# A change to a kernel

A Trainium2 kernel in raw Bass. Each change is traced through the code before it is run; then its result is given, and at the end why.

## The inputs

From the reference program:

~~~python
D_MODEL = 1024
BATCH = 1
SEQ = 512
DEPTH = 2
N_MEM = 256
NORM_EPS = 1e-6
A_HEAD_DIM = 64
A_WIDTH = D_MODEL // 2
A_HEADS = A_WIDTH // A_HEAD_DIM
A_DECAY_LORA = 64
A_ICLR_LORA = 64
A_GATE_LORA = 128
A_COLS = 3 * A_WIDTH + A_DECAY_LORA + A_ICLR_LORA + A_GATE_LORA
A_GN_EPS = 64e-5
B_HEAD_DIM = 64
B_WIDTH = D_MODEL // 2
B_HEADS = B_WIDTH // B_HEAD_DIM
B_COLS = 4 * B_WIDTH
RET_CHUNK = 128
ROPE_BASE = 10000.0
HYB_COLS = A_COLS + B_COLS
C_HEAD_DIM = 64
C_V_DIM = 2 * C_HEAD_DIM
C_HEADS = D_MODEL // C_V_DIM
Q_BLOCK = 128
REL_BUCKETS = 32
REL_MAX_DIST = 128
X_HEADS = 4
X_HEAD_DIM = D_MODEL // X_HEADS
D_FF = 4 * D_MODEL
N_EVEN = (DEPTH + 1) // 2
N_ODD = DEPTH // 2
MEM_LEN = 256
EPS = 1e-6
NEG_INF = -1e30
FORCE_SCORE = 1e4
POOL_WIDTH = D_MODEL // 2
POOL_WINDOWS = (2, 4, 8, 16)
POOL_GROUPS = len(POOL_WINDOWS)
POOL_GROUP_DIM = POOL_WIDTH // POOL_GROUPS
DN_WIDTH = D_MODEL - POOL_WIDTH
DN_HEAD_DIM = 128
DN_HEADS = DN_WIDTH // DN_HEAD_DIM
def setup_inputs(seed=0):
    out = dict(first_inputs(seed))
    for name, value in second_inputs(seed + 1).items():
        if name != "x":
            out[name + "_2"] = value
    return out
def setup_inputs(seed=0):
    import zlib
    import numpy as np
    out = dict(_drawn_inputs(seed))
    spreads = {}
    factors = {'mem_norm_w': 8.0,
     'norm_cross_w': 8.0,
     'rwkv_w2': 5.689,
     'rwkv_ln_w': 6.351,
     'rwkv_ln_b': 4.937,
     'ret_ln_w': 5.169,
     'diff_lq1': 5.17,
     'diff_lq2': 8.0,
     'diff_ln_w': 6.114,
     'a_o_norm_2': 3.269,
     'c_ln_2': 3.265,
     'c_pe_k_2': 8.0,
     'c_pe_v_2': 2.906,
     'xa_ln_2': 8.0,
     'xa_mem_ln_2': 6.455}
    for name, (base, spread) in spreads.items():
        noise = np.random.default_rng([zlib.crc32(name.encode()), seed]).standard_normal(out[name].shape)
        drawn = base * np.exp(spread * noise) if base else spread * noise
        out[name] = jnp.asarray(drawn.astype(out[name].dtype))
    for name, factor in factors.items():
        out[name] = (out[name] * factor).astype(out[name].dtype)
    return out
~~~

## The kernel

This version passes the check below. Parts that the changes do not touch are left out, as marked.

~~~python
from contextlib import ExitStack, contextmanager
from functools import partial
import math
import numpy as np
import concourse.bass as bass
from concourse import mybir
F32 = mybir.dt.float32
F32R = mybir.dt.float32r
ACT = mybir.ActivationFunctionType
ALU = mybir.AluOpType
AX = mybir.AxisListType
P = 128
D = 1024
T = 512
M = 256
KD = D // P
NT = T // P
# ... lines 18 to 20 left out
EPS = 1e-6
GN_EPS = 64e-5
CH = 64
# ... lines 24 to 27 left out
NSA_HEADS, NSA_GROUPS, HD = 16, 4, 64
CMP_LEN, CMP_STRIDE = 32, 16
N_CMP = T // CMP_STRIDE - 1
# ... lines 31 to 73 left out
        for _, _, _, nk, _, _, padded in blocks:
# ... lines 75 to 83 left out
    out, at = {}, 0
# ... lines 85 to 92 left out
    row, col = (i % CH)[:, None], np.arange(CH)[None, :]
# ... lines 94 to 100 left out
    inv = (np.float32(10000.0) ** (-np.arange(0, 64, 2, dtype=np.float32) / np.float32(64)))
# ... lines 102 to 143 left out
        self.sem, self.total, self.base = sem, 0, 0
    def up(self, n=1, times=1):
        self.total += n * times
        return n
    def at(self, n):
        return self.base + n
# ... lines 150 to 153 left out
        self.where, _ = place_blocks(weight_plan())
        self.blocks = [b for stage_blocks in self.where.values() for b in stage_blocks]
        self.vec_at, nvec = vector_plan()
        sb = lambda name, shape, dt=F32: ctx.enter_context(nc.sbuf_tensor(name, shape, dt))
        self.ps = ctx.enter_context(nc.psum_tensor("ps", [P, 8, 512], F32))
# ... lines 159 to 166 left out
        self.ident = self.masks[:, 0, :]
        self.ones = self.masks[:, 1, :]
        self.head_ones = self.masks[:, 2, :]
        self.before = self.tri[:, 0, :]
# ... lines 171 to 183 left out
    def v(self, name, col=0):
        at = self.vec_at[name][0] + col
        return self.vec[:, at:at + 1]
    @contextmanager
    def memory(self):
        with ExitStack() as ctx:
            def sb(name, shape, dt=F32):
                self.uses[name] = self.uses.get(name, 0) + 1
                name = name if self.uses[name] == 1 else f"{name}_{self.uses[name]}"
                return ctx.enter_context(self.nc.sbuf_tensor(name, shape, dt))
            yield sb
    def begin(self, name):
        s = self.counter(name)
        s.base = s.total
        return s
    @contextmanager
    def stage(self, *names):
        signals = [self.begin(n) for n in names]
        with self.nc.Block() as block:
            yield (block, *signals)
    def link(self, eng, ins, done):
        ins.then_inc(done.sem, done.up())
        eng.wait_ge(done.sem, done.total)
# ... lines 207 to 231 left out
def bc(ap, axis, n):
    shape = list(ap.shape)
    return ap.unsqueeze(axis).broadcast_to(shape[:axis] + [n] + shape[axis:])
# ... lines 235 to 239 left out
        for dst, name in self.loads:
# ... lines 241 to 246 left out
    for (b, _, width), form in zip(blocks, forms):
# ... lines 248 to 252 left out
    for _, _, t0, n in shapes:
# ... lines 254 to 271 left out
            def _(sp):
                side.load(sp)
            @block.gpsimd
            def _(pool):
                side.lo_parts(pool)
        @block.sync
        def _(sp):
            if tables:
                tables.issue(sp)
            for i, b in enumerate(blocks):
                c.load_ahead(sp, b[0] + 1 + RAW)
                if beside:
                    beside.sp(sp, i)
# ... lines 285 to 345 left out
        def _(act):
            work(act, c.make_hi, act_evac, act_side, late and (norm.late_roots, norm.late_row), None, beside and beside.act)
        @block.vector
        def _(dve):
            work(dve, c.make_lo, dve_evac, dve_side, late and (norm.late_sums, lambda dve: None), scale, beside and beside.dve)
class InverseRoots:
    def __init__(self, c, sums, dim, eps, col):
        self.c, self.sums, self.dim, self.eps = c, sums, dim, eps
        self.var, self.std, self.r, self.half, self.rstd = (col[:, i, :] for i in range(5))
        self.summed, self.var_ready, self.root_ready, self.step, self.ready = \
            (c.begin(n) for n in ("sum_ready", "var_ready", "root_ready", "root_step", "rstd_ready"))
    def root(self, act):
        act.wait_ge(self.var_ready.sem, self.var_ready.at(1))
        act.activation(self.std, self.var, ACT.Sqrt).then_inc(self.root_ready.sem, self.root_ready.up())
    def refine(self, dve):
        c, r, half, step = self.c, self.r, self.half, self.step
# ... lines 362 to 369 left out
    def __init__(self, c, name, sums, dim, eps, col, turn=0):
        self.c, self.sums, self.dim, self.eps, self.turn = c, sums, dim, eps, turn
        self.var, self.std, self.r, self.half, self.rstd = col
        open_signal = c.counter if turn else c.begin
        self.var_ready, self.root_ready, self.step = (open_signal(f"{name}_{part}") for part in ("var_ready", "root_ready", "root_step"))
    def variance(self, dve):
        dve.tensor_scalar(self.var, self.sums, 1.0 / self.dim, self.eps, ALU.mult, ALU.add).then_inc(self.var_ready.sem, self.var_ready.up())
    def root(self, act):
        act.wait_ge(self.var_ready.sem, self.var_ready.at(self.turn + 1))
        act.activation(self.std, self.var, ACT.Sqrt).then_inc(self.root_ready.sem, self.root_ready.up())
    def refine(self, dve):
        c = self.c
        dve.wait_ge(self.root_ready.sem, self.root_ready.at(self.turn + 1))
        c.link(dve, dve.reciprocal(self.r, self.std), self.step)
        c.link(dve, dve.scalar_tensor_tensor(self.half, self.r, -0.5, self.r, ALU.mult, ALU.mult), self.step)
        c.link(dve, dve.tensor_tensor(self.half, self.half, self.var, ALU.mult), self.step)
        c.link(dve, dve.scalar_tensor_tensor(self.rstd, self.half, 1.5, self.r, ALU.add, ALU.mult), self.step)
class Norm:
    POOL = 3
    def __init__(self, c, src, n_tok, weight, out_hi, out_lo, buf, col, source=None, row=None):
        self.late, self.row = row is not None, row
        self.c, self.src, self.weight, self.hi, self.lo, self.buf, self.source = c, src, weight, out_hi, out_lo, buf, source
        self.n_tok, self.col = n_tok, col
    def start(self):
        c = self.c
        self.roots = InverseRoots(c, c.ps[:, 4, 0:self.n_tok // P], D, EPS, self.col)
        self.landed, self.square, self.added, self.spread, self.normed, self.hi_ready, self.lo_pool, self.lo_dve = \
# ... lines 397 to 400 left out
        sem, n = (self.lo_pool, k + 1) if k < self.POOL else (self.lo_dve, k + 1 - self.POOL)
# ... lines 402 to 466 left out
    def emit(self, block, first=None):
# ... lines 468 to 470 left out
        def _(sp):
            self.load(sp)
# ... lines 473 to 482 left out
        def _(dve):
            if not self.late:
                self.add_squares(range(KD), dve)
                self.roots.refine(dve)
            self.apply(range(KD), dve)
        if not self.late:
            @block.tensor
            def _(pe):
                self.sums(pe)
                self.spread_roots(pe)
        @block.gpsimd
        def _(pool):
            if first:
                c.make_lo(pool, first[0], first[2])
            if not in_place:
                self.lo_parts(pool)
class DoubleNorm(Norm):
    def __init__(self, c, n_tok, first_weight, weight, out_hi, out_lo, buf, buf2, col, row, row1):
        super().__init__(c, c.hT, n_tok, None, out_hi, out_lo, buf, col, row=row)
        self.first_weight, self.second_weight, self.buf2, self.row1 = first_weight, weight, buf2, row1
        n = n_tok // P
        self.both = col[:, 10, 0:KD]
        self.r12, self.ratio = col[:, 11, 0:n], col[:, 12, 0:n]
# ... lines 506 to 523 left out
        for roots in self.pair:
# ... lines 525 to 569 left out
        self.c, self.src, self.hi, self.lo = c, src, hi, lo
    def wait_split(self, pe, k):
        pe.wait_ge(self.lo_ready[k % 2].sem, self.lo_ready[k % 2].at(k // 2 + 1))
    def emit(self, block, first=None):
        hi_ready, *self.lo_ready = (self.c.begin(n) for n in ("split_hi_ready", "split_lo_ready_dve", "split_lo_ready_pool"))
        @block.scalar
        def _(act):
            for k in range(KD):
                act.activation(self.hi[:, k, :], self.src[:, k, :], ACT.Copy).then_inc(hi_ready.sem, hi_ready.up())
# ... lines 579 to 584 left out
        def _(dve):
            lo_parts(dve, 0)
        @block.gpsimd
        def _(pool):
            lo_parts(pool, 1)
def mlp(c, name, weight):
    G = FF // 512
    blocks = c.where[name]
    b0, off0, _ = blocks[0]
# ... lines 594 to 599 left out
    with c.memory() as sb:
# ... lines 601 to 605 left out
        with c.stage("relu_ready", "u_ready", "u_hi_ready", "u_lo_ready", "sum_taken") as \
# ... lines 607 to 705 left out
            def _(pe):
# ... lines 707 to 727 left out
                def back(g, at, n, before):
# ... lines 729 to 749 left out
def tile_evac(dst, scale=1.0):
# ... lines 751 to 753 left out
def output_and_cross(c, sb, out_name, y, cross):
# ... lines 755 to 762 left out
    kT = sb("x_kT", [P, KD, M])
# ... lines 764 to 774 left out
    qT = y
# ... lines 776 to 779 left out
def cross_core(c, sb, qT, kT, v, o_hi, o_lo):
    Q = T // 2
    units = [(h, slice(Q * i, Q * i + Q)) for h in range(4) for i in range(2)]
    last = len(units) - 1
    prob = [sb(f"x_prob{i}", [P, 2, M]) for i in range(2)]
    probT = [sb(f"x_probT{i}", [P, NM, Q]) for i in range(2)]
    neg_max, total, inv = (sb(n, [P, 2, 2]) for n in ("x_neg_max", "x_total", "x_inv"))
    with c.stage("scores_ready", "max_ready", "exp_ready", "inv_ready", "probs_ready", "turned", "turned_taken", "o_ready",
                 "o_hi_ready", "o_lo_ready") as (block, scores, max_ready, exp_ready, inv_ready, probs, turned, turned_taken, o_ready,
                                                 o_hi_ready, o_lo_ready):
        S = lambda n: c.ps[:, n % 2, :].rearrange("p (i m) -> p i m", m=M)
# ... lines 791 to 831 left out
        def _(act):
# ... lines 833 to 840 left out
            def take_o(n):
                h, q = units[n]
                act.wait_ge(o_ready.sem, o_ready.at(n + 1))
                act.activation(o_hi[:, 2 * h:2 * h + 2, q], O(n), ACT.Copy).then_inc(o_hi_ready.sem, o_hi_ready.up())
# ... lines 845 to 857 left out
        def _(dve):
# ... lines 859 to 861 left out
            def normalise(n):
                dve.wait_ge(exp_ready.sem, exp_ready.at(n + 1))
                c.link(dve, dve.reciprocal(inv[:, n % 2, :], total[:, n % 2, :]), inv_ready)
                dve.tensor_tensor(prob[n % 2][:, :, :], prob[n % 2][:, :, :], bc(inv[:, n % 2, :], 2, M), ALU.mult) \
                   .then_inc(probs.sem, probs.up())
# ... lines 867 to 883 left out
def head_norm(c, y, n, heads, dim, eps, buf, center=False, gain=None, gate=None, out=None):
    w = P // heads
    N = n * NT * heads
    dim_ones = c.ones if heads == 1 else c.head_ones
    with c.memory() as sb, c.stage("mean_ready", "centered", "square_ready", "rstd_spread", "norm_ready", "gated") as \
            (block, mean, centered, square, spread, normed, gated):
        col = sb("head_col", [P, 5, N])
        roots = InverseRoots(c, c.ps[:, 0, 0:N], dim, eps, col)
# ... lines 892 to 914 left out
        def _(act):
            for j in range(n):
                if center:
                    act.wait_ge(centered.sem, centered.at(j + 1))
                act.activation(buf[:, j, :], y[:, j, :], ACT.Square).then_inc(square.sem, square.up())
        @block.vector
        def _(dve):
            if center:
                for j in range(n):
                    dve.wait_ge(mean.sem, mean.at(j + 1))
                    dve.scalar_tensor_tensor(y[:, j, :], c.ps[:, 4 + j, :], -1.0 / dim, y[:, j, :], ALU.mult, ALU.add) \
                       .then_inc(centered.sem, centered.up())
        @block.scalar
        def _(act):
            roots.root(act)
        @block.vector
        def _(dve):
            roots.refine(dve)
            for j in range(n):
# ... lines 934 to 940 left out
                ins.then_inc(normed.sem, normed.up())
            for j in range(n) if gate is not None else ():
                dve.wait_ge(normed.sem, normed.at(j + 1))
                dve.tensor_tensor(out[:, j, :], y[:, j, :], gate[:, j, :], ALU.mult).then_inc(gated.sem, gated.up())
def diff_mixer(c, cross):
    H, lam_init = 8, 0.8 - 0.6 * math.exp(-0.3)
    with c.memory() as sb:
        o = sb("d_o", [P, H, T])
        gain = sb("d_gain", [P, 1])
        with c.memory() as sb2:
            qT, kT = sb2("d_qT", [P, H, T]), sb2("d_kT", [P, H, T])
            v = sb2("d_v", [P, NT, D])
            bias = sb2("d_bias", [P, H, T])
            neg_lam = sb2("d_neg_lam", [P, 1])
            def evac(act, t, psum, done):
                if t < 8:
                    ins = act.activation(qT[:, t, :], psum, ACT.Copy, scale=HD ** -0.5)
                elif t < 16:
                    ins = act.activation(kT[:, t - 8, :], psum, ACT.Copy)
                else:
                    b, i = divmod(t - 16, NT)
                    ins = act.activation(v[:, i, 256 * b:256 * b + 256], psum[:, 0:256], ACT.Copy)
                ins.then_inc(done.sem, done.up())
            with c.memory() as sb3:
                x_hi, x_lo = sb3("d_x_hi", [P, KD, T], F32R), sb3("d_x_lo", [P, KD, T], F32R)
# ... lines 966 to 974 stand in the diff
    def __init__(self, c, sb, bias, neg_lam, gain, H, lam_init):
        self.c, self.bias, self.neg_lam, self.gain, self.H, self.lam_init = c, bias, neg_lam, gain, H, lam_init
        self.bucket, self.table, self.rows, self.flip = sb("d_bucket", [33, T + P]), sb("d_table", [33, H]), sb("d_rows", [H, T + P]), sb("d_flip", [P, P])
        self.lam4 = sb("d_lam4", [P, 4, HD])
        self.lam_dot, self.lam_exp = sb("d_lam_dot", [P, 2]), sb("d_lam_exp", [P, 2])
        self.row_set, self.table_landed, self.rows_ready, self.rows_copied, self.rows_stored, self.bias_landed, self.flipped, self.taken_act, \
            self.taken_dve, self.lam_prod, self.lam_dot_ready, self.lam_exp_ready, self.lam_ready = \
            (c.begin(n) for n in ("mask_row_set", "table_landed", "rows_ready", "rows_copied", "rows_stored", "bias_landed", "bias_flipped",
                                  "bias_taken_act", "bias_taken_dve", "lam_prod_ready", "lam_dot_ready", "lam_exp_ready", "lam_ready"))
    def sp(self, sp, i):
# ... lines 985 to 991 left out
        elif i == 4:
# ... lines 993 to 996 left out
            sp.dma_start(self.bias[:, :, :], mirrored).then_inc(self.bias_landed.sem, self.bias_landed.up(16))
    def pe(self, pe, i):
# ... lines 999 to 1004 left out
        elif i >= self.FLIPS and 2 * (i - self.FLIPS) < self.H:
# ... lines 1006 to 1009 left out
            else:
                pe.wait_ge(self.taken_act.sem, self.taken_act.at(h // 2))
                pe.wait_ge(self.taken_dve.sem, self.taken_dve.at(h // 2))
            for n in range(2):
                pe.matmul(c.ps[:, 6 + n, :], self.flip[:, :], self.bias[:, h + n, :], start=True, stop=True).then_inc(self.flipped.sem, self.flipped.up())
    def act(self, act, i):
# ... lines 1016 to 1023 left out
        elif i >= self.FLIPS and 2 * (i - self.FLIPS) < self.H:
            h = 2 * (i - self.FLIPS)
            act.wait_ge(self.flipped.sem, self.flipped.at(h + 1))
            act.activation(self.bias[:, h, :], c.ps[:, 6, :], ACT.Copy).then_inc(self.taken_act.sem, self.taken_act.up())
    def dve(self, dve, i):
        c = self.c
        if i == 0:
            dve.memset(self.table[32:33, :], MASKED).then_inc(self.row_set.sem, self.row_set.up())
            dve.tensor_scalar(self.gain[:, :], c.v("diff_ln_w"), 1.0 - self.lam_init, None, ALU.mult).then_inc(self.lam_ready.sem, self.lam_ready.up())
        elif i == 2:
            dve.wait_ge(self.table_landed.sem, self.table_landed.at(64))
            c.link(dve, dve.tensor_tensor(self.lam4[:, 0:4:2, :], self.lam4[:, 0:4:2, :], self.lam4[:, 1:4:2, :], ALU.mult), self.lam_prod)
            dve.tensor_reduce(self.lam_dot[:, :], self.lam4[:, 0:4:2, :], AX.X, ALU.add).then_inc(self.lam_dot_ready.sem, self.lam_dot_ready.up())
        elif i == 5:
            dve.wait_ge(self.lam_exp_ready.sem, self.lam_exp_ready.at(1))
            dve.scalar_tensor_tensor(self.neg_lam[:, :], self.lam_exp[:, 1:2], -self.lam_init, self.lam_exp[:, 0:1], ALU.add, ALU.subtract) \
               .then_inc(self.lam_ready.sem, self.lam_ready.up())
        elif i >= self.FLIPS and 2 * (i - self.FLIPS) < self.H:
# ... lines 1042 to 1057 stand in the diff
                i, h = units[n]
                if n >= 2:
                    pe.wait_ge(logits.sem, logits.at(n - 1))
                for m in range(2):
                    mm = pe.matmul(c.ps[:, 2 * (n % 2) + m, 0:P * (i + 1)], qT[64 * m:64 * m + 64, h, P * i:P * i + P],
                                   kT[64 * m:64 * m + 64, h, 0:P * (i + 1)], start=True, stop=True)
# ... lines 1064 to 1070 stand in the diff
                    mm = pe.transpose(c.ps[:, 4 + n % 2, P * k:P * k + P], prob[n % 3][:, 0, P * k:P * k + P], c.ident)
                mm.then_inc(turned.sem, turned.up())
# ... lines 1073 to 1084 stand in the diff
                if n + 2 <= last:
                    score(n + 2)
# ... lines 1087 to 1093 stand in the diff
                w, s = P * (units[n][0] + 1), n % 3
                act.wait_ge(logits.sem, logits.at(n + 1))
                for m in range(2):
                    x = prob[s][:, m, 0:w]
                    ins = act.activation(x, x, ACT.Exp, scale=-1.0, bias=neg_max[:, s, m:m + 1], accum_out=total[:, s, m:m + 1])
                ins.then_inc(exp_ready.sem, exp_ready.up())
            def take_turned(n):
                w = P * (units[n][0] + 1)
                act.wait_ge(turned.sem, turned.at(n + 1))
# ... lines 1103 to 1120 stand in the diff
                i, h = units[n]
                w, s = P * (i + 1), n % 3
                dve.wait_ge(scores.sem, scores.at(n + 1))
                if n >= 3:
                    dve.wait_ge(turned.sem, turned.at(n - 2))
                for m in range(2):
                    ins = dve.tensor_tensor_reduce(prob[s][:, m, 0:w], c.ps[:, 2 * (n % 2) + m, 0:w], bias[:, h, T - w:T], -1.0, 3.0e38,
                                                   ALU.add, ALU.min, neg_max[:, s, m:m + 1])
                ins.then_inc(logits.sem, logits.up())
# ... lines 1130 to 1145 stand in the diff
            for n in range(len(units)):
                if n + 2 <= last:
# ... lines 1148 to 1157 stand in the diff
        def _(pe):
            for p in range(NT):
                for j in range(4):
                    mm = pe.transpose(c.ps[:, p, P * j:P * j + P], src[:, j, P * p:P * p + P], c.ident)
                mm.then_inc(turned.sem, turned.up())
        @block.scalar
        def _(act):
            for p in range(NT):
                act.wait_ge(turned.sem, turned.at(p + 1))
                act.activation(dst[:, p, :], c.ps[:, p, :], ACT.Copy).then_inc(taken.sem, taken.up())
def invert(c, W, aT, t, tT, am, x, multiply, mask, units):
# ... lines 1169 to 1174 left out
    with c.stage("am_ready", "init_done", "x_done", "x_taken", "tx_done", "t_ready", "products_done", "masked") as \
            (block, am_ready, init_done, x_done, x_taken, tx_done, t_ready, done, masked):
        @block.gpsimd
        def _(pool):
            for k in range(U + steps):
                b, u = divmod(k, U)
                if b == 0:
                    pool.wait_ge(masked.sem, masked.at(u + 1))
# ... lines 1183 to 1186 left out
                pool.tensor_tensor(am[k % 2], aT[u], bc(c.tri[:, 4 + b, :], 1, W), ALU.mult).then_inc(am_ready.sem, am_ready.up())
# ... lines 1188 to 1230 left out
        def _(act):
            for s in range(steps):
                act.wait_ge(x_done.sem, x_done.at(s + 1))
                if s >= 2:
                    act.wait_ge(tx_done.sem, tx_done.at(s - 1))
                act.activation(x[s % 2], c.ps[:, s % 2, 0:CH * W].rearrange("p (i t) -> p i t", t=CH), ACT.Copy) \
                   .then_inc(x_taken.sem, x_taken.up())
# ... lines 1238 to 1257 left out
def rwkv_mixer(c, y):
    y_a = y[:, 0:4, :]
    with c.memory() as sb:
# ... lines 1261 to 1263 left out
        with c.memory() as sb2:
            x_hi, x_lo = sb2("r_x_hi", [P, KD, T], F32R), sb2("r_x_lo", [P, KD, T], F32R)
            PAD = 4
# ... lines 1267 to 1269 left out
                def _(dve):
                    dve.memset(pad[:, :, 0:1], 0.0).then_inc(edge_set.sem, edge_set.up())
# ... lines 1272 to 1299 left out
            def _(pe):
                for j in range(4):
                    pe.matmul(c.ps[:, j, :], g2[:, P * j:P * j + P], gd, start=True, stop=True).then_inc(gate_ready.sem, gate_ready.up())
# ... lines 1303 to 1314 left out
def rwkv_prepare(c, sh, r, k, v, gd, a, kk, lw, tok_b, tok_k, tok_v, chunk_decay, tables, cum, e, lora, sb):
# ... lines 1316 to 1320 left out
        def _(sp):
            head_tables.issue(sp)
# ... lines 1323 to 1338 left out
    var, std, r0, half, inv = (e_rows[:, i, :] for i in range(5))
# ... lines 1340 to 1362 left out
        def _(act):
            for j in range(4):
                act.wait_ge(kk_ready.sem, kk_ready.at(j + 1))
                act.activation(e[:, j, :], kk[:, j, :], ACT.Square).then_inc(square.sem, square.up())
            act.wait_ge(var_ready.sem, var_ready.at(1))
            act.activation(std, var, ACT.Sqrt).then_inc(root.sem, root.up())
# ... lines 1369 to 1406 left out
        def _(pe):
            for j in range(4):
                pe.wait_ge(bonus.sem, bonus.at(j + 1))
                pe.matmul(c.ps[:, j, :], c.head_ones, e[:, j, :], start=True, stop=True).then_inc(summed.sem, summed.up())
# ... lines 1411 to 1423 left out
        def _(pool):
            for j in range(4):
                pool.tensor_tensor(a[:, j, :], a[:, j, :], kk[:, j, :], ALU.mult).then_inc(ab_ready.sem, ab_ready.up())
# ... lines 1427 to 1429 left out
        def _(dve):
            dve.tensor_tensor(lw[:, :, :], k[:, :, :], e[:, :, :], ALU.mult).then_inc(step.sem, step.up())
# ... lines 1432 to 1434 left out
        def _(act):
            act.activation(e[:, :, :], cum[:, :, :], ACT.Exp, scale=-1.0).then_inc(exp_ready.sem, exp_ready.up())
        @block.vector
        def _(dve):
            dve.wait_ge(exp_ready.sem, exp_ready.at(1))
            dve.tensor_tensor(a[:, :, :], a[:, :, :], e[:, :, :], ALU.mult).then_inc(step.sem, step.up())
            dve.tensor_tensor(k[:, :, :], k[:, :, :], e[:, :, :], ALU.mult).then_inc(step.sem, step.up())
    turn(c, kk, lw)
def rwkv_chunks(c, sb, r, k, a, kk, tok_a, tok_b, tok_k, tok_v, chunk_decay, work, spare):
    H = 8
# ... lines 1445 to 1455 left out
        left, right, _, _ = kinds[n // NT]
        if n >= 2:
            pe.wait_ge(masked.sem, masked.at(n - 1))
        for h, j, rows, _ in heads:
# ... lines 1460 to 1464 left out
    def mask(dve, n, done, masked):
        dve.wait_ge(done.sem, done.at(n + 1))
        dst = kinds[n // NT][3][n % NT].rearrange("p (b i) t -> p b i t", b=2)
# ... lines 1468 to 1512 left out
        def _(dve):
            dve.memset(state[:, 0, :, :], 0.0).then_inc(state_set.sem, state_set.up())
            for p in range(NT):
                dve.wait_ge(u0_done.sem, u0_done.at(p + 1))
                dve.tensor_copy(u0[p], c.ps[:, 4 + p % 2, :]).then_inc(u0_taken.sem, u0_taken.up())
    chunks = [(n, n // 2, n % 2, halves[n % 2]) for n in range(T // CH)]
    last = len(chunks) - 1
# ... lines 1520 to 1556 left out
        def _(act):
            for n, p, i, half in chunks:
                act.wait_ge(carried_done.sem, carried_done.at(n + 1))
                act.activation(r[:, :, CH * n:CH * n + CH], c.ps[:, 4 + i, 0:4 * CH].rearrange("p (j t) -> p j t", t=CH), ACT.Copy) \
                   .then_inc(carried_taken.sem, carried_taken.up())
# ... lines 1562 to 1593 left out
        self.swapped, self.part, self.rotated, self.turned, self.kz_ready = (c.begin(n) for n in ("swapped", "sin_part", "rotated", "turned", "kz_ready"))
# ... lines 1595 to 1634 left out
def retention_mixer(c, y_b):
    H = 8
    with c.memory() as sb:
# ... lines 1638 to 1660 left out
        o, square = sb("t_o", [P, NT, T]), sb("t_square", [P, 2, T])
        state, faded = sb("t_state", [P, NT - 1, 4, P]), sb("t_faded", [P, 4, P])
        weighted = [sb(f"t_weighted{i}", [P, H, P]) for i in range(2)]
        sums, col = sb("t_sums", [P, NT, H]), sb("t_col", [P, NT, 5, H])
        heads = [(4 * (h % 2) + h // 2, h // 2, slice(64 * (h % 2), 64 * (h % 2) + 64), slice(64 * h, 64 * h + 64)) for h in range(H)]
        halves = [slice(0, 64), slice(64, 128)]
        by_head = lambda ap: ap.rearrange("p (h d) -> p h d", d=HD)
        with c.stage("scores_done", "weighted", "update_done", "faded", "state_ready", "state_set", "o_done", "square_ready", "sum_ready", "normed", "turned", "gated") as \
                (block, scores, weights_ready, update_done, fading, state_ready, state_set, o_done, square_ready, summed, normed, turned, gated):
            roots = [TokenRoots(c, "ret", sums[:, p, :], HD, EPS, [col[:, p, n, :] for n in range(5)], turn=p) for p in range(NT)]
            @block.tensor
            def _(pe):
# ... lines 1673 to 1698 left out
                def turn_back(p):
# ... lines 1700 to 1717 left out
            def _(pool):
                pool.memset(state[:, :, :, :], 0.0).then_inc(state_set.sem, state_set.up())
# ... lines 1720 to 1728 left out
            def _(dve):
# ... lines 1730 to 1750 left out
                def sum_squares(p):
                    dve.wait_ge(square_ready.sem, square_ready.at(p + 1))
                    dve.tensor_reduce(sums[:, p, :], by_head(square[:, p % 2, :]), AX.X, ALU.add).then_inc(summed.sem, summed.up())
                    dve.wait_ge(summed.sem, summed.at(p + 1))
                    roots[p].variance(dve)
                def normalise(p):
                    roots[p].refine(dve)
                    dve.tensor_tensor(by_head(o[:, p, :]), by_head(c.ps[:, 4 + p % 2, :]), bc(roots[p].rstd, 2, HD), ALU.mult).then_inc(normed.sem, normed.up())
                def gate_part(p):
                    tok = slice(P * p, P * p + P)
                    dve.wait_ge(turned.sem, turned.at(p + 1))
# ... lines 1762 to 1767 left out
                for p in range(NT):
# ... lines 1769 to 1771 left out
                    normalise(p)
                    if p + 2 < NT:
                        weigh(p + 2)
                    if p:
                        gate_part(p - 1)
                gate_part(NT - 1)
class Pooling:
    PAD = 16
# ... lines 1780 to 1786 stand in the diff
    def pe(self, pe, i):
        if i == 5:
            self.tables.wait(pe)
            for g in range(4):
                pe.wait_ge(self.x_ready.sem, self.x_ready.at(g + 1))
                pe.matmul(self.c.ps[:, 4 + g, :], self.w[:, g, :], self.x[:, g, :], start=True, stop=True).then_inc(self.done.sem, self.done.up())
    def act(self, act, i):
        if i == 6:
            for g in range(4):
                act.wait_ge(self.done.sem, self.done.at(g + 1))
                act.activation(self.x[:, g, :], self.c.ps[:, 4 + g, :], ACT.Copy, scale=self.c.v("a_pool_scale_2", g)).then_inc(self.scaled.sem, self.scaled.up())
    def dve(self, dve, i):
        c, step, PAD, taken = self.c, self.step, self.PAD, self.c.signals["linear_tile_taken"]
# ... lines 1800 to 1805 left out
        for g, (src, dst) in enumerate(((u, s1), (s1, s2), (s2, s1), (s1, s2))):
# ... lines 1807 to 1809 left out
        if i == 4:
            self.tables.wait(dve)
            for g in range(4):
# ... lines 1813 to 1816 left out
                dve.tensor_tensor(self.x[:, g, 0:PAD], self.edge[:, g, :], u[:, g, PAD:2 * PAD], ALU.subtract).then_inc(self.x_ready.sem, self.x_ready.up())
        if i in (8, 9):
            self.norm.normalise_source(dve, range(4 * (i - 8), 4 * (i - 8) + 4))
def pool_delta_mixer(c, y):
    H, W = 4, 4
    y_dn = y[:, 4:8, :]
    with c.memory() as sb:
# ... lines 1824 to 1827 left out
        with c.memory() as sb2:
            x_hi, x_lo = sb2("g_x_hi", [P, KD, T], F32R), sb2("g_x_lo", [P, KD, T], F32R)
            RING, PAD = 3, Pooling.PAD
            pad = sb2("g_pad", [P, RING, W - 1 + T])
            u, sums = sb2("p_u", [P, 4, PAD + T]), sb2("p_sums", [P, 2 * 4 * (PAD + T)])
            s1, s2 = (sums[:, 4 * (PAD + T) * n:4 * (PAD + T) * (n + 1)].rearrange("p (g t) -> p g t", g=4) for n in range(2))
            inv, edge, pool_w = sb2("p_inv", [P, 4, PAD]), sb2("p_edge", [P, 4, PAD]), sb2("p_w", [P, 4, P])
# ... lines 1835 to 1839 left out
                def _(dve):
                    dve.memset(pad[:, :, 0:W - 1], 0.0).then_inc(edge_set.sem, edge_set.up())
# ... lines 1842 to 1876 left out
        aT, attnT, t, tT = ([sb(f"g_{n}{p}", [P, H, CH])[:, :, :] for p in range(NT)] for n in ("aT", "attnT", "t", "tT"))
# ... lines 1878 to 1889 left out
        def mask(dve, n, done, masked):
            _, dst, weight = kinds[n // NT]
# ... lines 1892 to 1899 left out
def delta_prepare(c, sb, ab, q, k, v, d, d_beta, tok_w, tok_v, tok_k, chunk_decay, carry, q_root):
    H, N = 4, T // CH
# ... lines 1902 to 1905 left out
    square = sb("g_sq", [P, 2 * H, T])
# ... lines 1907 to 1910 left out
    roots = TokenRoots(c, "delta0", c.ps[:, 0, 0:32], 1, EPS, [root_cols[:, n, :] for n in range(5)])
    by_head = lambda bank: c.ps[:, bank, :].rearrange("p (m v) -> p m v", v=P)
# ... lines 1913 to 1919 left out
        def _(sp):
            sp.dma_start(pick[:, :, :], c.dram["pick_row"]).then_inc(landed.sem, landed.up(16))
            sp.dma_start(ab_consts[:, :], c.dram["delta_consts"]).then_inc(landed.sem, landed.up(16))
            sp.wait_ge(landed.sem, landed.at(32))
# ... lines 1924 to 2029 left out
        def _(pool):
            pool.wait_ge(decay_step.sem, decay_step.at(3))
            pool.tensor_tensor(d[:, :, :], d[:, :, :], bc(c.upto, 1, 4 * H), ALU.mult).then_inc(masked.sem, masked.up())
def delta_chunks(c, sb, work, q, tT, attnT, u0, wT, tok_w, tok_v, tok_k, chunk_decay, carry, q_root, o_buf, gate, y):
    H = 4
# ... lines 2035 to 2053 left out
        def _(act):
            for p in range(NT):
                act.wait_ge(w_done.sem, w_done.at(p + 1))
                act.activation(wT[:, p, :, :, :], c.ps[:, 2 + 2 * (p % 2):4 + 2 * (p % 2), 0:4 * CH].rearrange("p g (m t) -> p g m t", t=CH), ACT.Copy) \
                   .then_inc(w_taken.sem, w_taken.up())
        @block.vector
        def _(dve):
            for p in range(NT):
                dve.wait_ge(u0_done.sem, u0_done.at(p + 1))
                dve.tensor_copy(u0[:, p, :], c.ps[:, p % 2, :]).then_inc(u0_taken.sem, u0_taken.up())
    o = o_buf.rearrange("p h t -> p (h t)").rearrange("p (n v) -> p n v", v=2 * P)
    square, sums, col = sb("g_square", [P, 2, 2, P]), sb("g_sums", [P, 2 * T // CH]), sb("g_o_col", [P, 5, 2 * T // CH])
    with c.stage("ws_done", "new_ready", "delta_done", "decayed", "state_ready", "carried_done", "o_done", "carried_taken", "y_ready", "o_taken", "norm_ready",
# ... lines 2067 to 2069 left out
        last = len(chunks) - 1
# ... lines 2071 to 2073 left out
        roots = [TokenRoots(c, f"delta{b}", sums[:, by_run(b)], P, EPS, [col[:, k, by_run(b)] for k in range(5)]) for b in range(2)]
        pairs = [(hh, g) for hh in range(2) for g in range(2)]
        head = lambda hh, g: slice(P * (2 * g + hh), P * (2 * g + hh) + P)
        at = lambda hh: slice(P * hh, P * hh + P)
        own_bank = (5, 1)
        @block.tensor
        def _(pe):
            def turn_back(b):
# ... lines 2082 to 2136 left out
        def _(dve):
# ... lines 2138 to 2141 left out
            def variance(b):
                dve.wait_ge(o_taken.sem, o_taken.at(HALF_RUN * (b + 1)))
                for _ in range(2):
                    c.link(dve, dve.tensor_tensor(sums[:, by_run(b)], sums[:, by_run(b)], q_root[:, by_run(b)], ALU.mult), normed_step)
                roots[b].variance(dve)
            def normalise(b):
                roots[b].refine(dve)
                c.link(dve, dve.tensor_tensor(roots[b].rstd, roots[b].rstd, q_root[:, by_run(b)], ALU.mult), normed_step)
                part = o[:, HALF_RUN * b:HALF_RUN * (b + 1), :].rearrange("p n v -> p (n v)").rearrange("p (m v) -> p m v", v=P)
                dve.tensor_tensor(part, part, bc(roots[b].rstd, 2, P), ALU.mult).then_inc(normed.sem, normed.up())
# ... lines 2152 to 2202 left out
                def _(dve):
                    dve.memset(kvc[:, NSA_GROUPS, :], 0.0).then_inc(cleared.sem, cleared.up())
# ... lines 2205 to 2244 left out
        def _(sp):
            bias_table.issue(sp)
# ... lines 2247 to 2275 left out
        def _(dve):
            dve.wait_ge(gates_turned.sem, gates_turned.at(1))
            c.link(dve, dve.tensor_copy(gates[:, :, :], c.ps[:, 6, 0:48 * NT].rearrange("p (i g) -> p i g", g=48)), gates_ready)
            tables.wait(dve)
            for i in range(NT):
                dve.tensor_scalar(gates[:, i, 0:48:3], gates[:, i, 0:48:3], any_key[:, i:i + 1], None, ALU.mult).then_inc(gates_ready.sem, gates_ready.up())
def nsa_compressed(c, sb, q, gates, ckT, cprobT, bias, bias_table):
    H, HH = NSA_HEADS, NSA_HEADS // 2
    prob = sb("n_cprob", [P, 2, H, N_CMP])
# ... lines 2285 to 2349 left out
    units = [(j, i) for j in range(NSA_HEADS // 2) for i in range(NT)]
    last = len(units) - 1
    pieces = [(s, m) for m in range(2) for s in range(2)]
    prob = [{(s, m): slots[4 * n + 2 * m + s] for s, m in pieces} for n in range(3)]
    probT = [{(s, m): slots[12 + 4 * n + 2 * m + s] for s, m in pieces} for n in range(2)]
    neg_max, total, inv = (sb(n, [P, 3, 4]) for n in ("n_neg_max", "n_total", "n_inv"))
    at = lambda s, m: slice(2 * m + s, 2 * m + s + 1)
# ... lines 2357 to 2438 left out
            def take_o(n):
                j, i = units[n]
                act.wait_ge(o_ready.sem, o_ready.at(n + 1))
                act.activation(q[:, j, P * i:P * i + P], c.ps[:, 7, 0:P], ACT.Copy).then_inc(o_taken.sem, o_taken.up())
# ... lines 2443 to 2515 left out
        for step in steps[stop] if isinstance(stop, slice) else steps[:stop]:
# ... lines 2517 to 2519 left out
            def _(sp):
                sp.dma_start(dram["out"], c.hT[:, :, :]).then_inc(stored.sem, stored.up(16))
                sp.wait_ge(stored.sem, stored.at(16))
# ... lines 2523 to 2525 left out
        for name, layer, row, nk, col, n, padded in blocks:
# ... lines 2527 to 2576 left out
~~~

## The check

Each version is built for the chip and then run in the instruction-level simulator with its race detector on. The run must end, and the outputs must be finite and agree with the reference within bounds. A version can fail by a data race, a semaphore race, a deadlock, NaN or inf, wrong values, a read of memory that it has not written, or a refusal by the build. The simulator fills memory that was never written with NaN and refuses most reads of bytes that still belong to an earlier tile. The race detector takes semaphore waits and drains, with what follows from them, as order. Queue order serves between TensorE's matmuls and transposes, except in the row-tile case below; on another engine it does not order a compute instruction's write after an earlier compute instruction's read, whatever the distance. It also counts as data races, when nothing orders them, two engines on one PSUM bank and 32-partition quadrant, reads included; two matmuls from different row tiles of one tiling mode into one bank and quadrant; and two Pool instructions in which different Q7 cores both read or both write the same 16 partitions, the cores being counted from each operand's start partition. A wait on an engine's compute instruction covers its earlier compute instructions. Most reads of SBUF or PSUM bytes last written under another tensor's name are refused, padding included.

## Change 1, to the kernel above

~~~diff
--- before.py
+++ after.py
@@ -966,9 +966,7 @@
                 linear(c, "diff", x_hi, x_lo, T, ["T"] * 8 + ["N"] * 4, act_evac=evac,
                        norm=Norm(c, c.hT, T, lambda k: c.v("norm_mix_w", 8 + k), x_hi, x_lo, o, sb3("norm_col", [P, 5, NT]), row=sb3("norm_row", [P, T])[:, :]),
                        beside=DiffTables(c, sb3, bias, neg_lam, gain, H, lam_init))
-            diff_core(c, sb2, qT, kT, v, o, bias, neg_lam, H)
-        with c.memory() as sb2:
-            head_norm(c, o, H, 1, 128, EPS, sb2("d_sq", [P, H, T]), gain=lambda j: gain[:, :])
+            diff_core(c, sb2, qT, kT, v, o, bias, neg_lam, gain, H)
         output_and_cross(c, sb, "diff_out", o, cross)
 class DiffTables:
     FLIPS = 7
@@ -1042,16 +1040,25 @@
             h = 2 * (i - self.FLIPS) + 1
             dve.wait_ge(self.flipped.sem, self.flipped.at(h + 1))
             dve.tensor_copy(self.bias[:, h, :], c.ps[:, 7, :]).then_inc(self.taken_dve.sem, self.taken_dve.up())
-def diff_core(c, sb, qT, kT, v, o, bias, neg_lam, H):
+def diff_core(c, sb, qT, kT, v, y, bias, neg_lam, gain, H):
     units = [(i, h) for i in range(NT) for h in range(H)]
     last = len(units) - 1
     prob = [sb(f"d_prob{n}", [P, 2, T]) for n in range(3)]
     attnT = [sb(f"d_attnT{n}", [P, T]) for n in range(2)]
-    neg_max, total, inv = (sb(n, [P, 3, 2]) for n in ("d_neg_max", "d_total", "d_inv"))
-    ratio = sb("d_ratio", [P, 3, 1])
-    with c.stage("scores_ready", "logits_ready", "exp_ready", "inv_ready", "ratio_ready", "attn_ready", "attn_scaled", "turned",
-                 "turned_taken", "o_ready", "o_taken") as \
-            (block, scores, logits, exp_ready, inv_ready, ratio_ready, attn_ready, scaled, turned, turned_taken, o_ready, o_taken):
+    neg_max, total = (sb(n, [P, 3, 2]) for n in ("d_neg_max", "d_total"))
+    inv, ratio = sb("d_inv", [P, 4, 2]), sb("d_ratio", [P, 3, 1])
+    o, square = sb("d_o_tok", [P, NT, H * P]), sb("d_square", [P, H * P])
+    sums, col = sb("d_sums", [P, NT * H]), sb("d_col", [P, 5, NT * H])
+    by_head = lambda ap: ap.rearrange("p (h e) -> p h e", e=P)
+    BATCHES = (slice(0, 3 * H), slice(3 * H, 4 * H))
+    with c.stage("scores_ready", "logits_ready", "exp_ready", "inv_ready", "ratio_ready", "attn_ready", "turned",
+                 "turned_taken", "o_ready", "o_taken", "square_ready", "sum_ready", "normed", "swapped", "taken_act", "taken_dve") as \
+            (block, scores, logits, exp_ready, inv_ready, ratio_ready, attn_ready, turned, turned_taken, o_ready, o_taken, square_ready, summed,
+             normed, turned_back, back_act, back_dve):
+        roots = [TokenRoots(c, "delta0", sums[:, b], P, EPS, [col[:, k, b] for k in range(5)], turn=n) for n, b in enumerate(BATCHES)]
+        rounds = [(i, r) for i in range(NT) for r in range(2)]
+        during = 28
+        back_taken = (back_act, back_dve)
         @block.tensor
         def _(pe):
             def score(n):
@@ -1064,7 +1071,7 @@
                 mm.then_inc(scores.sem, scores.up())
             def turn_attn(n):
                 i, h = units[n]
-                pe.wait_ge(scaled.sem, scaled.at(n + 1))
+                pe.wait_ge(attn_ready.sem, attn_ready.at(n + 1))
                 if n >= 2:
                     pe.wait_ge(turned_taken.sem, turned_taken.at(n - 1))
                 for k in range(i + 1):
@@ -1073,12 +1080,24 @@
             def values(n):
                 i, h = units[n]
                 pe.wait_ge(turned_taken.sem, turned_taken.at(n + 1))
-                if n >= 2:
+                if n >= during:
+                    pe.wait_ge(back_taken[n % 2].sem, back_taken[n % 2].at((n - during) // 2 + 1))
+                elif n >= 2:
                     pe.wait_ge(o_taken.sem, o_taken.at(n - 1))
                 for k in range(i + 1):
-                    mm = pe.matmul(c.ps[:, 6 + n % 2, 0:P], v[:, k, P * h:P * h + P], attnT[n % 2][:, P * k:P * k + P],
+                    mm = pe.matmul(c.ps[:, 6 + n % 2, 0:P], attnT[n % 2][:, P * k:P * k + P], v[:, k, P * h:P * h + P],
                                    start=k == 0, stop=k == i)
                 mm.then_inc(o_ready.sem, o_ready.up())
+            def turn_back(m):
+                i, r = rounds[m]
+                pe.wait_ge(normed.sem, normed.at(i + 1))
+                if m < 6:
+                    pe.wait_ge(o_taken.sem, o_taken.at(during + m - 1))
+                else:
+                    pe.wait_ge(back_taken[m % 2].sem, back_taken[m % 2].at(m // 2))
+                for h in range(4):
+                    mm = pe.transpose(c.ps[:, 6 + m % 2, P * h:P * h + P], o[:, i, P * (4 * r + h):P * (4 * r + h) + P], c.ident)
+                mm.then_inc(turned_back.sem, turned_back.up())
             score(0)
             score(1)
             for n in range(len(units)):
@@ -1087,7 +1106,12 @@
                 turn_attn(n)
                 if n >= 1:
                     values(n - 1)
+                if n >= during:
+                    turn_back(n - during)
             values(last)
+            for m in range(last + 1 - during, len(rounds)):
+                turn_back(m)
+        back = lambda m: (y[:, 4 * rounds[m][1]:4 * rounds[m][1] + 4, P * rounds[m][0]:P * rounds[m][0] + P], c.ps[:, 6 + m % 2, :].rearrange("p (h t) -> p h t", t=P))
         @block.scalar
         def _(act):
             def exp(n):
@@ -1103,18 +1127,38 @@
                 if n >= 2:
                     act.wait_ge(o_ready.sem, o_ready.at(n - 1))
                 act.activation(attnT[n % 2][:, 0:w], c.ps[:, 4 + n % 2, 0:w], ACT.Copy).then_inc(turned_taken.sem, turned_taken.up())
+            def take_o(n):
+                i, h = units[n]
+                act.wait_ge(o_ready.sem, o_ready.at(n + 1))
+                act.activation(o[:, i, P * h:P * h + P], c.ps[:, 6 + n % 2, 0:P], ACT.Copy, scale=inv[:, n % 4, 0:1]) \
+                   .then_inc(o_taken.sem, o_taken.up())
+                if h == H - 1:
+                    if i:
+                        act.wait_ge(summed.sem, summed.at(i))
+                    act.wait_ge(o_taken.sem, o_taken.at(n + 1))
+                    act.activation(square[:, :], o[:, i, :], ACT.Square).then_inc(square_ready.sem, square_ready.up())
+            def take_back(m):
+                dst, src = back(m)
+                act.wait_ge(turned_back.sem, turned_back.at(m + 1))
+                act.activation(dst, src, ACT.Copy, scale=gain[:, :]).then_inc(back_act.sem, back_act.up())
             exp(0)
             exp(1)
             for n in range(len(units)):
                 if n + 2 <= last:
                     exp(n + 2)
                 take_turned(n)
-        @block.gpsimd
-        def _(pool):
-            for n, (i, h) in enumerate(units):
-                x = prob[n % 3][:, 0, 0:P * (i + 1)]
-                pool.wait_ge(attn_ready.sem, attn_ready.at(n + 1))
-                pool.tensor_scalar(x, x, inv[:, n % 3, 0:1], 1.0, ALU.mult, ALU.mult).then_inc(scaled.sem, scaled.up())
+                if n >= 2:
+                    take_o(n - 2)
+                if n == 26:
+                    roots[0].root(act)
+                if n >= during and n % 2 == 0:
+                    take_back(n - during)
+            take_o(last - 1)
+            take_o(last)
+            for m in range(last + 1 - during, len(rounds), 2):
+                if m == 6:
+                    roots[1].root(act)
+                take_back(m)
         @block.vector
         def _(dve):
             def logit(n):
@@ -1130,16 +1174,22 @@
             def combine(n):
                 w, s = P * (units[n][0] + 1), n % 3
                 dve.wait_ge(exp_ready.sem, exp_ready.at(n + 1))
-                if n >= 3:
-                    dve.wait_ge(scaled.sem, scaled.at(n - 2))
-                c.link(dve, dve.reciprocal(inv[:, s, :], total[:, s, :]), inv_ready)
-                c.link(dve, dve.scalar_tensor_tensor(ratio[:, s, :], total[:, s, 0:1], neg_lam[:, :], inv[:, s, 1:2], ALU.mult, ALU.mult), ratio_ready)
+                if n >= 4:
+                    dve.wait_ge(o_taken.sem, o_taken.at(n - 3))
+                c.link(dve, dve.reciprocal(inv[:, n % 4, :], total[:, s, :]), inv_ready)
+                c.link(dve, dve.scalar_tensor_tensor(ratio[:, s, :], total[:, s, 0:1], neg_lam[:, :], inv[:, n % 4, 1:2], ALU.mult, ALU.mult), ratio_ready)
                 dve.scalar_tensor_tensor(prob[s][:, 0, 0:w], prob[s][:, 1, 0:w], ratio[:, s, :], prob[s][:, 0, 0:w], ALU.mult, ALU.add) \
                    .then_inc(attn_ready.sem, attn_ready.up())
-            def take_o(n):
-                i, h = units[n]
-                dve.wait_ge(o_ready.sem, o_ready.at(n + 1))
-                dve.tensor_copy(o[:, h, P * i:P * i + P], c.ps[:, 6 + n % 2, 0:P]).then_inc(o_taken.sem, o_taken.up())
+            def sum_squares(i):
+                dve.wait_ge(square_ready.sem, square_ready.at(i + 1))
+                c.link(dve, dve.tensor_reduce(sums[:, H * i:H * i + H], by_head(square[:, :]), AX.X, ALU.add), summed)
+            def normalise(i):
+                root = col[:, 4, H * i:H * i + H]
+                dve.tensor_tensor(by_head(o[:, i, :]), by_head(o[:, i, :]), bc(root, 2, P), ALU.mult).then_inc(normed.sem, normed.up())
+            def take_back(m):
+                dst, src = back(m)
+                dve.wait_ge(turned_back.sem, turned_back.at(m + 1))
+                dve.tensor_scalar(dst, src, gain[:, :], None, ALU.mult).then_inc(back_dve.sem, back_dve.up())
             logit(0)
             logit(1)
             combine(0)
@@ -1148,10 +1198,22 @@
                     logit(n + 2)
                 if n + 1 <= last:
                     combine(n + 1)
-                if n >= 2:
-                    take_o(n - 2)
-            take_o(last - 1)
-            take_o(last)
+                if n in (10, 18, 26):
+                    sum_squares(n // 8 - 1)
+                if n == 26:
+                    roots[0].variance(dve)
+                elif n == 27:
+                    roots[0].refine(dve)
+                    for i in range(3):
+                        normalise(i)
+                if n >= during and n % 2:
+                    take_back(n - during)
+            sum_squares(3)
+            roots[1].variance(dve)
+            take_back(5)
+            roots[1].refine(dve)
+            normalise(3)
+            take_back(7)
 def turn(c, src, dst):
     with c.stage("turned", "turned_taken") as (block, turned, taken):
         @block.tensor
@@ -1780,7 +1842,7 @@
     def __init__(self, c, y_pool, u, s1, s2, inv, edge, w, norm):
         self.c, self.x, self.u, self.s1, self.s2, self.inv, self.edge, self.w, self.norm = c, y_pool, u, s1, s2, inv, edge, w, norm
         self.tables = Tables(c, "nsa_tables_landed", (inv[:, :, :], "pool_inv"), (w[:, :, :], "pool_w"))
-        self.step, self.x_ready, self.done, self.scaled = (c.begin(n) for n in ("masked", "x_ready", "y_done", "scaled"))
+        self.step, self.x_ready, self.done, self.scaled = (c.begin(n) for n in ("step", "x_ready", "y_done", "scaled"))
     def sp(self, sp, i):
         if i == 1:
             self.tables.issue(sp)
~~~

### Trace

1. The diff, hunk by hunk.
- `diff_mixer`: drops the `head_norm` scope with `d_sq`; passes `gain` and the buffer `o` (now `y`) into `diff_core`.
- Set-up: `inv` grows to 4 slots; adds `d_o_tok`, `d_square`, `d_sums`, `d_col`, signals `square_ready`, `sum_ready`, `normed`, `swapped`, `taken_act`, `taken_dve`, and two `TokenRoots` named `delta0`; drops `attn_scaled`.
- PE: `turn_attn` waits on `attn_ready`; `values` swaps its operands; `turn_back` transposes into banks 6 and 7.
- ACT: `take_o`, squares, roots, even `take_back`. The Pool block is removed.
- DVE: `combine` waits on `o_taken`; new sums, refinement, normalising, odd `take_back`.
- `Pooling`: its step signal is renamed from `masked` to `step`.

2. Does the space hold? Inside the same outer scope, the earlier `sb3` scope held `d_x_hi` and `d_x_lo` (32,768 bytes), `d_bucket` and `d_rows` (2,560 each), `d_flip` 512, `d_lam4` 1,024 and the norm row 2,048: over 41,400. `diff_core` now holds prob 12,288, attnT 4,096, o 16,384, square 4,096, and under 1,000 of small tensors: about 37,700. That fits below a peak already reached.

3. Operand swap. `pe.matmul(..., attnT[n % 2][:, P * k:P * k + P], v[:, k, P * h:P * h + P]` has keys on the partitions of both, so the output is [query, value column]. The Trainium skill's TensorE page gives `lhsT.T @ rhs`, which fits. The deferred factor `scale=inv[:, n % 4, 0:1]` is per query, which is now the partition. `combine` leaves prob0 + prob1·total0·neg_lam/total1; times 1/total0 this is the former value.

4. Are `inv` slots safe? `combine(4)` waits `o_taken.at(1)`, that is `take_o(0)`, before it rewrites slot 0; `combine(31)` waits 28, `take_o(27)`, slot 3. `take_o(n)` sees its `inv` through attn_ready, turned, turned_taken and o_ready. Slot 3 is first written by `combine(3)` before any reader. Closed.

5. Removed Pool block: which order went with it? `ratio[s]` is reused after three units; the reciprocal's `c.link` waits on DVE itself before the new ratio is written, covering the earlier reader. `prob[s]` is rewritten by `logit(n)` only after `turned.at(n - 2)`, and `turn_attn(n-3)` itself waited `attn_ready.at(n-2)`. `total[s]` is rewritten by `exp(n)` behind `logits`, which DVE raises after that same wait. `neg_max[s]` follows the same chain.

6. Banks 6 and 7 near the end. PE order on bank 6: values 26, back 0, values 28, back 2, values 30, back 4, back 6. On bank 7: values 27, back 1, values 29, back 3, values 31, back 5, back 7.
- back 0 waits `o_taken.at(27)`, `take_o(26)`; values 28 waits `back_act` 1, which is `take_back(0)`.
- back 2 waits 29; values 30 waits `back_act` 2; back 4 waits 31; back 6 waits `back_act` 3, `take_back(4)`.
- Bank 7: 28, `back_dve` 1, 30, `back_dve` 2, 32, `back_dve` 3.
Each write follows the read of the previous occupant, and each reader waits on `o_ready` or `turned_back`. ACT and DVE therefore never overlap in a bank with PE or each other.

7. Can these waits cycle? At n=26 ACT reaches `roots[0].root` after `take_o(24)`; DVE's variance at n=26 needs square 3, made by ACT at n=25, and `combine(27)` needs `exp(27)`, ACT n=25, and `take_o(23)`. So the root is met and DVE n=27 refines after `combine(28)`.
PE n=28: `score(30)` and `turn_attn(28)` precede back 0, so ACT can run `exp(30)`, `take_turned(28)`, `take_o(26)`, then `take_back(0)`. PE n=29: values 28 meets `back_act` 1; back 1 needs `take_o(27)` at ACT n=29, whose `exp(31)` needs `logit(31)`, issued by DVE before `take_back(1)`. `combine(30)` also precedes that take, so `turn_attn(30)` is free. At n=30 and 31 the pattern repeats: `combine(31)` needs `exp(31)`, ACT n=29, and `o_taken` 28; `take_o(29)` follows values 29.
Tail: values 31 needs `take_back(3)`, DVE n=31. ACT then takes o 30, o 31 and squares; DVE sums and forms variance; back 4 and 5 need `o_taken` 31 and 32; ACT takes back 4, then root 1; DVE takes back 5, refines and normalises row 3; back 6 and 7 have normed 4. No cycle.

8. Squares and sums. At `take_o(7)` (ACT n=9) the square is taken after `o_taken.at(8)`; DVE sums it at n=10. `take_o(15)` waits `summed.at(1)`, `take_o(23)` 2, `take_o(31)` 3, from DVE n=10, 18, 26. The single `square` buffer is thus free each time. `normalise` rewrites `o[:, i, :]` after the square's reader finished, since DVE waited `square_ready`; PE reads it behind `normed.at(i+1)`.

9. Roots. `turn=0` begins `delta0_*` and `turn=1` takes the same counter without rebasing, so root 1 waits for the second increment. Slices are 0:24 and 24:32 of `col` and `sums`, all written before reading; `normalise(i)` reads `col[:, 4, 8i:8i+8]`, linked at the end of `refine`. Later uses begin `delta0` afresh.

10. Output. `back(m)` pairs `y[:, 4r:4r+4, Pi:Pi+P]` with bank columns split by head, matching the transposed heads 4r to 4r+3; the partition is then the value column, so `gain` applies per partition. The dimension 128 and `EPS` equal the former norm's. ACT and DVE read PSUM and write fp32 SBUF, which is legal.

11. `Pooling`: is `step` live elsewhere in that `linear` stage? The lines naming the side signals there are left out, so nothing is concluded; the printed lines use it consistently as one counter. Whether the new names pass the limit on semaphores cannot be counted from the printed lines.

12. Weighing: no fault was reached on any schedule. The riskiest new access is `values(28)` and later sharing banks with `turn_back`; it is closed by `back_taken[n % 2].at((n - during) // 2 + 1)`. The remaining doubt is the renamed `step` and the count of semaphores. The forecast is that the version passes.

Verdict before the run: it passes the check (chance of passing: 85 in 100).

### Result

The version passed the check. It also gave the right result on a Trainium2 chip.

## Why change 1 passed

A near version failed with a data race:

~~~text
PsumBankConflict: PSUM bank conflict (core 0): Activation READ(ps) and the earlier PE WRITE(ps) both use PSUM bank 6, partitions 0-31, and nothing orders them: the earlier instruction is PE instruction #6301 and engine Activation is only synchronized with PE instructions through #6300.
Prior Instruction I-9699 :  PE Matmult wait:S[turned_taken]>=26 out=[dt.float32@ps_set+3200:[[4096, 128], [1, 128]]] in=[dt.float32@d_v_set+128:[[4096, 128], [1, 128]], dt.float32@d_attnT1_set:[[512, 128], [1, 128]]] start_tensor_calc=True stop_tensor_calc=True tile_size=(128, 128) tile_position=(0, 0)  update:S[o_ready]++1
[cut]
~~~

From that version to this one (the hunks that bear on the fault; 3 others are left out):

~~~diff
--- before.py
+++ after.py
@@ -1080,8 +1081,10 @@
                 i, h = units[n]
                 pe.wait_ge(turned_taken.sem, turned_taken.at(n + 1))
-                if n >= 4:
-                    pe.wait_ge(o_taken.sem, o_taken.at(n - 3))
+                if n >= during:
+                    pe.wait_ge(back_taken[n % 2].sem, back_taken[n % 2].at((n - during) // 2 + 1))
+                elif n >= 2:
+                    pe.wait_ge(o_taken.sem, o_taken.at(n - 1))
                 for k in range(i + 1):
-                    mm = pe.matmul(c.ps[:, 6, P * (n % 4):P * (n % 4) + P], attnT[n % 2][:, P * k:P * k + P], v[:, k, P * h:P * h + P],
+                    mm = pe.matmul(c.ps[:, 6 + n % 2, 0:P], attnT[n % 2][:, P * k:P * k + P], v[:, k, P * h:P * h + P],
                                    start=k == 0, stop=k == i)
                 mm.then_inc(o_ready.sem, o_ready.up())
@@ -1127,5 +1131,5 @@
                 i, h = units[n]
                 act.wait_ge(o_ready.sem, o_ready.at(n + 1))
-                act.activation(o[:, i, P * h:P * h + P], c.ps[:, 6, P * (n % 4):P * (n % 4) + P], ACT.Copy, scale=inv[:, n % 4, 0:1]) \
+                act.activation(o[:, i, P * h:P * h + P], c.ps[:, 6 + n % 2, 0:P], ACT.Copy, scale=inv[:, n % 4, 0:1]) \
                    .then_inc(o_taken.sem, o_taken.up())
                 if h == H - 1:
~~~

The place that could most easily break is the double buffering of the attention output. Passing, `values(n)` writes `c.ps[:, 6 + n % 2, 0:P]`, so while Activation reads unit n, PE fills the other bank. The bank returns at unit n+2, and `elif n >= 2:` with `o_taken.at(n - 1)` makes PE wait for `take_o(n-2)`; from unit 28 on, `back_taken` takes that part.

The near version put every unit in bank 6, at columns `P * (n % 4)`, and waited only for `o_taken.at(n - 3)` from unit 4. The message's write fits unit 1: `ps_set+3200` is 6·512+128, `d_v_set+128` is head 1, `d_attnT1` is the odd buffer, and both start and stop are true, which needs i = 0; `turned_taken` >= 26 then implies a base of 24. The read is likely `take_o(0)`: Activation has just waited in `take_turned(2)` for the transpose issued before `values(1)`, likely #6300. Disjoint columns do not help.

The deciding rule is the check's and the message's: two engines may not touch one PSUM bank and quadrant unordered. The Trainium skill's PSUM page says the same of the hardware, reads included. The near version on a chip: not run.

The trace in hindsight. Step 6 decided it. Its PE order and wait values for both banks recount correctly, as do the 41,472 and 37,724 bytes behind step 2 and the waits in steps 4, 7 and 8. 

Step 6 covers banks 6 and 7 only "near the end". The waits for units below 28, where the near version failed at unit 1, get no trace of their own, although their reader moved from DVE to Activation. Its closing sentence on overlap is wider than the units it counted.

Step 11 rested on left-out lines for `step` and for the number of semaphores. The result settles both doubts, and the space estimate too.

To carry over. When PSUM results are regrouped into slots, check for each write that the other engine's last read of that bank and quadrant is ordered, since disjoint columns give no protection; trace the first units as well as the tail.
